# A change to a kernel

A Trainium2 kernel in raw Bass. Each change is traced through the code before it is run; then its result is given, and at the end why.

## The inputs

From the reference program:

~~~python
D_MODEL = 1024
BATCH = 1
SEQ = 512
DEPTH = 2
ATTN_HEADS = 8
ATTN_HEAD_DIM = 64
ATTN_WIDTH = ATTN_HEADS * ATTN_HEAD_DIM
IDX_HEADS = 4
IDX_HEAD_DIM = 64
MAX_TOPK = 256
Q_BLOCK = 128
HGRN_HEADS = 4
HGRN_KEY_DIM = 128
HGRN_VAL_DIM = 128
HGRN_F_WIDTH = HGRN_HEADS * HGRN_KEY_DIM
HGRN_WIDTH = HGRN_HEADS * HGRN_VAL_DIM
HGRN_CHUNK = 64
D_FF = -(-8 * D_MODEL // (3 * 256)) * 256
ROPE_THETA = 10000.0
EPS = 1e-6
IN_WIDTHS = (ATTN_WIDTH, ATTN_WIDTH, ATTN_WIDTH,
             IDX_HEADS * IDX_HEAD_DIM, IDX_HEAD_DIM, IDX_HEADS,
             HGRN_F_WIDTH, HGRN_F_WIDTH, HGRN_WIDTH, HGRN_WIDTH,
             D_MODEL, D_MODEL)
D_IN = sum(IN_WIDTHS)
DEPTH_2 = 1
N_META = 16
GRID_W = 64
HEAD_DIM = 64
A_HEADS = 8
A_KV_HEADS = 2
A_GROUP = A_HEADS // A_KV_HEADS
A_WIDTH = A_HEADS * HEAD_DIM
A_KV_WIDTH = A_KV_HEADS * HEAD_DIM
B_HEADS = 4
B_VDIM = 2 * HEAD_DIM
B_WIDTH = B_HEADS * B_VDIM
MIX_WIDTH = A_WIDTH + B_WIDTH
_drawn_inputs = setup_inputs
def setup_inputs(seed=0):
    out = dict(first_inputs(seed))
    for name, value in second_inputs(seed + 1).items():
        if name != "x":
            out[name + "_2"] = value
    return out
def setup_inputs(seed=0):
    import zlib
    import numpy as np
    out = dict(_drawn_inputs(seed))
    spreads = {}
    factors = {'norm_mix': 4.128,
     'norm_ffn': 3.59,
     'q_norm': 8.0,
     'k_norm': 8.0,
     'hgrn_norm': 8.0,
     'hgrn_lower_bound': 4.838,
     'a_q_norm_g_2': 8.0,
     'a_k_norm_g_2': 8.0,
     'b_lambda_q2_2': 21.706,
     'b_lambda_k2_2': 64.0,
     'meta_tokens_2': 3.763,
     'b_q_norm_g_2': 8.0,
     'b_k_norm_g_2': 8.0,
     'b_lambda_q1_2': 5.399,
     'b_lambda_k1_2': 8.0,
     'b_subln_g_2': 8.0,
     'ffn_norm_g_2': 8.0}
    for name, (base, spread) in spreads.items():
        noise = np.random.default_rng([zlib.crc32(name.encode()), seed]).standard_normal(out[name].shape)
        drawn = base * np.exp(spread * noise) if base else spread * noise
        out[name] = __import__('jax').numpy.asarray(drawn.astype(out[name].dtype))
    for name, factor in factors.items():
        out[name] = (out[name] * factor).astype(out[name].dtype)
    return out
~~~

## The kernel

This version passes the check below. Parts that the changes do not touch are left out, as marked.

~~~python
from contextlib import ExitStack
import numpy as np
import concourse.bass as bass
from concourse import mybir
F32 = mybir.dt.float32
F32R = mybir.dt.float32r
I32 = mybir.dt.int32
ACT = mybir.ActivationFunctionType
ALU = mybir.AluOpType
AX = mybir.AxisListType
P = 128
D = 1024
T = 512
KT = D // P
TB = T // P
LAYERS = 2
# ... lines 17 to 22 left out
AH, AD = 8, 64
IH = 4
HH = 4
WSLOTS = 6
# ... lines 27 to 41 left out
META = 16
TM = T + META
L2 = LAYERS
GRID = 64
R2_NAMES = ("qa0", "qa1", "qa2", "qa3", "qb0", "qb1", "qb2", "qb3", "ka0", "kb0", "kb1", "kb2", "kb3", "mk")
C2_COSA, C2_SINA, C2_COSB, C2_SINB = (TM * i for i in range(4))
C2_W = 4 * TM
R0, Q0 = 11 * LAYERS, 8 * LAYERS
# ... lines 50 to 66 left out
def weight_plan():
    chunks, tiles, ready, midway = [], [], {}, [0]
    def tile(name, bank, chunk_end=True):
        tiles.append((name, bank))
        midway[0] += not chunk_end
        ready[name] = ("w_used", len(chunks)) if chunk_end else ("acc_ready", midway[0])
# ... lines 73 to 95 left out
    def second_mixer(l):
        for i, n in enumerate(R2_NAMES[:-1]):
            chunks.append((l, n))
            tile((l, n), i if i < 4 else (i - 4) % 3)
        tile((l, "mk"), 3)
        chunks.append((l, "va"))
        tile((l, "va"), 0)
        tile((l, "vam"), 1)
# ... lines 104 to 111 stand in the diff
        else:
            second_mixer(l)
        for i in range(KT):
            chunks.append((l, f"wo{i}"))
# ... lines 116 to 128 left out
    bank = dict(tiles)
    seq, before, last, used = {}, {}, {}, [0] * NB
    for n, b in tiles:
        before[n], last[b] = last.get(b), n
        seq[n] = used[b]
        used[b] += not counted_apart(n[1])
    index = {n: i for i, n in enumerate(chunks)}
    return chunks, index, ready, bank, seq, before
PAIRS_1 = AH // 2
RELU_BANKS = (6, 7, 4)
SCORE_BANKS = ((3, 7), (1, 2))
TURN_BANKS = ((1, 2), (4, 5))
# ... lines 141 to 146 stand in the diff
    return TB * min(u, PAIRS_A) + 2 * max(0, u - PAIRS_A)
def turn_of(t, odd):
    u, b = divmod(t, TB)
    if u < PAIRS_A:
        return turns_before(u) + b
    return turns_before(u) + b // 2 if b % 2 == odd else None
def program(nc, wst, xin, pos, cst, vec, cst2, meta, gates, out):
    chunks, index, ready, bankof, seq, before = weight_plan()
    ctx = ExitStack()
    with ctx:
        origin = -(-nc.sbuf_base // 32) * 32
        def sbt(name, kb, *dims, dt=F32):
            shape = [P, *dims]
            return nc.alloc_sbuf_tensor_at(name, shape, dt, offset=origin + int(kb * 1024))
        x_sb = sbt("x_sb", 0, KT, T)
        h_hi = sbt("h_hi", 16, KT, T, dt=F32R)
        h_lo = sbt("h_lo", 32, KT, T, dt=F32R)
# ... lines 164 to 171 left out
        WK = 107.25
# ... lines 173 to 210 left out
        xm, sqm = sbt("xm", WK + 98, KT, META), sbt("sqm", WK + 98.5, KT, META)
        hm_hi = sbt("hm_hi", WK + 99, KT, META, dt=F32R)
        hm_lo = sbt("hm_lo", WK + 99.5, KT, META, dt=F32R)
        kc2 = sbt("kc2", WK, C2_W)
        qab, kab = sbt("qab", WK + 9, 8, T), sbt("kab", WK + 25, 5, TM)
        va_sb, vam_sb = sbt("va_sb", WK + 38, 4, P), sbt("vam_sb", WK + 40, P)
        vb_sb, vbm_sb = sbt("vb_sb", WK + 41, 4, T), sbt("vbm_sb", WK + 49, T)
        raw2 = [sbt(f"raw2{i}", WK + 51 + 2 * i, T) for i in range(TURNS)]
        rsq2 = [sbt(f"rsq2{i}", WK + 63 + 2 * i, T) for i in range(2)]
        rrs2 = [sbt(f"rrs2{i}", WK + 67 + 2 * i, T) for i in range(2)]
        rt3, rt4 = sbt("rt3", WK + 71, T), sbt("rt4", WK + 73, T)
# ... lines 222 to 230 stand in the diff
        ps = ctx.enter_context(nc.psum_tensor("ps", [P, 8 * 512], F32))
        def bank(b, lo=0, n=512):
            return ps[:, 512 * b + lo:512 * b + lo + n]
        def relu_tile(u, nk):
# ... lines 235 to 241 stand in the diff
        eps = small[:, 127:128]
        def sem(name):
            return ctx.enter_context(nc.semaphore(name))
# ... lines 245 to 248 left out
        w_used = sem("w_used")
# ... lines 250 to 268 left out
        rrs_ready = sem("rrs_ready")
        rope_done = sem("rope_done")
# ... lines 271 to 310 left out
        ysp_hi = sem("ysp_hi")
        ysp_lo = sem("ysp_lo")
# ... lines 313 to 332 left out
        s2_ready = sem("s2_ready")
        nm2_ready = sem("nm2_ready")
        e2_ready = sem("e2_ready")
# ... lines 336 to 342 left out
        tm_taken = sem("tm_taken")
        vz_clear = sem("vz_clear")
        vz_ready = sem("vz_ready")
# ... lines 346 to 351 stand in the diff
        yb_ready = sem("yb_ready")
        blk = ctx.enter_context(nc.Block())
        def complete(name):
            kind, value = ready[name]
            return (w_used if kind == "w_used" else acc_ready), value
        def taken(eng, name):
            l, n = name
            if n.startswith(("wo", "dn")):
                kind, i = n[:2], int(n[2])
                if i in tail(l, kind) and n[-1] != "b":
                    eng.wait_ge(x_half, l + 1)
                else:
                    eng.wait_ge(x_new, 8 * (2 * l + (kind == "dn")) + i + 1)
            elif n.startswith("ph"):
                eng.wait_ge(stage_used, 8 * l + int(n[2:]) + 1)
            elif n[0] == "g" and n[1].isdigit():
                eng.wait_ge(gs_ready, FT * l + int(n[1:]) + 1)
            elif n.startswith("u"):
                eng.wait_ge(act_ready, FT * l + int(n[1:]) + 1)
            else:
                eng.wait_ge(acc_free[bankof[name]], seq[name] + 1)
        def chain(eng, s):
            n = [0]
            def step(ins):
                n[0] += 1
                ins.then_inc(s, 1)
                return n[0]
            def after(k):
                eng.wait_ge(s, k)
            return step, after
        @blk.sync
        def _(eng):
# ... lines 384 to 391 left out
            with eng.Fori(1, rounds) as r:
                for s in range(WSLOTS):
                    eng.wait_ge(w_used, r * WSLOTS + (s + 1 - WSLOTS))
                    load(r * WSLOTS + s, s)
            for c in range(rounds * WSLOTS, len(chunks)):
                eng.wait_ge(w_used, c - WSLOTS + 1)
# ... lines 398 to 403 left out
        def _(eng):
# ... lines 405 to 428 left out
            def splits(lo, hi):
                first, last = -(-lo // WSLOTS), hi // WSLOTS
# ... lines 431 to 450 left out
        def _(eng):
# ... lines 452 to 466 left out
            def acc(name):
                eng.wait_ge(*complete(name))
                return bank(bankof[name])
            def free(ins, name):
                ins.then_inc(acc_free[bankof[name]], 1)
# ... lines 472 to 491 left out
            def normalise(n):
                square(n, 7, 0)
                for half, cols in enumerate(HALVES):
# ... lines 495 to 497 left out
                    for j in range(KT):
# ... lines 499 to 501 left out
                        eng.activation(h_hi[:, j, cols], htb[j % 2][:, cols], ACT.Copy).then_inc(hi_ready, 1)
            def scaled_top(n, j):
                if n == 2 * L2 + 1:
                    eng.wait_ge(w_used, index[(L2, "wo7")] + 1)
# ... lines 506 to 508 left out
                eng.activation(h_hi[:, j, :], x_sb[:, j, :], ACT.Copy, scale=vecs[:, g:g + 1]).then_inc(hi_ready, 1)
            def norm_behind(n):
# ... lines 511 to 526 left out
                eng.activation(bank(6), rstd[:, :], ACT.Copy).then_inc(rstd_ready, 1)
# ... lines 528 to 532 left out
                def tile(r, s):
                    eng.wait_ge(gs_ready, r * 2 + (FT * l + s + 1))
                    eng.activation(fs[s][:, :], fs[s][:, :], ACT.Silu).then_inc(silu_ready, 1)
                    eng.wait_ge(act_ready, r * 2 + (FT * l + s + 1))
                    eng.activation(a_hi[:, bass.ds(r * 2 + s, 1), :].rearrange("p o t -> p (o t)"), ft[s][:, :], ACT.Copy)\
                       .then_inc(act_top, 1)
# ... lines 539 to 541 left out
            def head_norm_2(r):
                w = 5 * META if R2_NAMES[r] == "mk" else T
                eng.wait_ge(rms_ready, Q0 + r + 1)
                if r >= 2:
                    eng.wait_ge(rope_done, R0 + r - 1)
                after(step(eng.activation(rrs2[r % 2][:, 0:w], bank(6 + r % 2, 0, w), ACT.Ln, scale=1.0 / AD, bias=eps)))
                eng.activation(rrs2[r % 2][:, 0:w], rrs2[r % 2][:, 0:w], ACT.Exp, scale=-0.5).then_inc(rrs_ready, 1)
            for l in range(LAYERS):
# ... lines 550 to 553 left out
                eng.activation(rope_sin, sin_t[:, :], ACT.Copy).then_inc(sin_ready, 1)
                for r, n in enumerate(("ik", "iq0", "iq1")):
                    a = acc((l, n))
                    if r == 0:
                        iw_rows = slice(AD, AD + IH)
                        eng.activation(iwt[iw_rows, :], a[iw_rows, :], ACT.Copy, scale=1.0 / 16).then_inc(iw_ready, 1)
# ... lines 560 to 562 left out
                eng.wait_ge(rope_done, 11 * l + 1)
                eng.dma_start(iqk[AD:P, 0, :], iqk[0:AD, 0, :]).then_inc(ik_dma, 16)
                def qk_copy(i):
# ... lines 566 to 568 left out
                    if r >= TURNS:
                        eng.wait_ge(rope_done, 11 * l + r - TURNS + 1)
# ... lines 571 to 579 left out
                def qk_norm(i):
# ... lines 581 to 583 left out
                    eng.activation(dst, dst, ACT.Exp, scale=-0.5).then_inc(rrs_ready, 1)
# ... lines 585 to 601 left out
                def results(p):
                    eng.wait_ge(y_ready, 4 * l + p + 1)
                    eng.activation(ya[:, p, :], bank(6), ACT.Copy).then_inc(y_taken, 1)
# ... lines 605 to 611 left out
                def turned(p):
                    for b in range(TB):
# ... lines 614 to 616 left out
                        eng.activation(pt_sb[0][:, 0:b + 1, b * P:(b + 1) * P],
                                       bank(TURN_BANKS[b % 2][0], 0, NKEYS[b]).rearrange("p (k q) -> p k q", q=P),
                                       ACT.Copy).then_inc(t_taken[0], 1)
# ... lines 620 to 682 left out
                def split_y(i):
# ... lines 684 to 686 left out
                    eng.activation(h_hi[:, i, :], src, ACT.Copy).then_inc(ysp_hi, 1)
                for h in range(HH):
# ... lines 689 to 691 left out
                    eng.activation(cross[h % 2][:, :], bank(2 + 2 * (h % 2), 0, 768), ACT.Copy).then_inc(cross_taken, 1)
                    gate_step(9 + h)
                    if h == HH - 1:
                        eng.wait_ge(w_used, index[(l, "gate15")] + 1)
# ... lines 696 to 712 left out
                def fetch(i):
# ... lines 714 to 716 left out
                    elif i == 0:
                        eng.wait_ge(gate_out[0], 128 * (l + 1))
                        eng.wait_ge(gate_out[1], 128 * (l + 1))
                        eng.wait_ge(ysp_lo, 8 * (l + 1))
# ... lines 721 to 729 left out
                for i in range(KT):
# ... lines 731 to 733 left out
                    eng.activation(m_hi[:, i, :], mt[i % 2][:, :], ACT.Copy).then_inc(m_top, 1)
# ... lines 735 to 752 left out
            for r in range(len(R2_NAMES)):
                n = (L2, R2_NAMES[r])
                w = 5 * META if n[1] == "mk" else T
                if n[1] == "mk":
                    acc(n)
                    eng.activation(kmt[0:META, :], ps[0:META, 3 * 512:3 * 512 + 5 * P], ACT.Copy).then_inc(kmt_ready, 1)
                    eng.wait_ge(mk_ready, 1)
                    a = bank(5)
                else:
                    a = acc(n)
                if r >= TURNS:
                    eng.wait_ge(rope_done, R0 + r - TURNS + 1)
                free(eng.activation(raw2[r % TURNS][:, 0:w], a[:, 0:w], ACT.Copy), n)
                taken(eng, n)
                exchange(R0 + r, raw2[r % TURNS], w)
                if r >= 2:
                    eng.wait_ge(rms_ready, Q0 + r - 1)
# ... lines 770 to 772 left out
            head_norm_2(len(R2_NAMES) - 1)
            free(eng.activation(va_sb[:, :, :].rearrange("p a b -> p (a b)"), acc((L2, "va")), ACT.Copy), (L2, "va"))
            eng.wait_ge(vz_clear, 1)
            eng.activation(vmz[0:META, 0:AD], acc((L2, "vam"))[0:META, 0:AD], ACT.Copy).then_inc(vz_ready, 1)
# ... lines 777 to 785 stand in the diff
                    eng.wait_ge(tm_ready, u - 1)
                for i in range(2):
                    s, col = 2 * t + i, 8 * (u % 2) + 2 * b + i
                    eng.wait_ge(nm2_ready, s + 1)
                    eng.activation(pe[u % 2][:, 2 * b + i, :], score_tile(u, i), ACT.Exp,
                                   bias=small[:, col:col + 1], accum_out=small[:, 16 + col:17 + col])\
                       .then_inc(e2_ready, 1)
            def turned(t):
# ... lines 794 to 800 left out
                eng.activation(pt2[0][:, :, b * P:(b + 1) * P], bank(4).rearrange("p (k q) -> p k q", q=P),
                               ACT.Copy).then_inc(t2_taken[0], 1)
            def turned_meta(u):
                rows = 2 * META if u < PAIRS_A else META
                eng.wait_ge(tm_ready, u + 1)
# ... lines 806 to 811 stand in the diff
                h = u - PAIRS_A
                if h:
                    eng.wait_ge(ysp_lo, 8 * L2 + 4 + h)
# ... lines 815 to 820 stand in the diff
                eng.activation(ors2[:, :], ors2[:, :], ACT.Exp, scale=-0.5).then_inc(ors2_ready, 1)
            def result_split(h):
                eng.wait_ge(yb_ready, h + 1)
                eng.activation(h_hi[:, 4 + h, :], osb2[:, :], ACT.Copy).then_inc(ysp_hi, 1)
            eng.wait_ge(rope_done, R0 + len(R2_NAMES))
            for t in range(STEPS + LAG + TB):
# ... lines 827 to 831 left out
                if b == 1 and u > PAIRS_A:
                    result_norm(u - 1 - PAIRS_A)
                if b == 2 and u > PAIRS_A:
                    result_split(u - 1 - PAIRS_A)
                if 0 <= t - LAG < STEPS:
# ... lines 837 to 842 stand in the diff
        def _(eng):
            step, after = chain(eng, vstep)
            step(eng.memset(small[:, :], 1.0))
# ... lines 846 to 850 left out
            def acc(name):
                eng.wait_ge(*complete(name))
                return bank(bankof[name])
            def norm(n, between={}):
                g = V_NORM + 8 * n
                for half, cols in enumerate(HALVES):
                    eng.wait_ge(rstd_ready, rstd_before(n) + half + 1)
                    done = tiles_before(n) + 8 * half
                    for j in range(KT + 1):
# ... lines 860 to 864 left out
                        if j:
                            i = j - 1
                            eng.wait_ge(hi_ready, done + i + 1)
                            eng.tensor_tensor(h_lo[:, i, cols], htb[i % 2][:, cols], h_hi[:, i, cols].bitcast(F32),
                                              ALU.subtract).then_inc(h_ready, 1)
                        if half == 0 and j in between:
                            between[j]()
            def scaled_rest(n, j):
                g = V_NORM + 8 * n + j
                eng.wait_ge(hi_ready, tiles_before(n) + j + 1)
                eng.scalar_tensor_tensor(h_lo[:, j, :], x_sb[:, j, :], vecs[:, g:g + 1], h_hi[:, j, :].bitcast(F32),
                                         ALU.mult, ALU.subtract).then_inc(h_ready, 1)
# ... lines 877 to 890 left out
            def tables():
# ... lines 892 to 895 left out
                eng.tensor_tensor(lbv[2], b1, lbv[0], ALU.subtract).then_inc(tab_done, 1)
# ... lines 897 to 948 left out
            def ffn(l):
                chunk0 = index[(l, "g0")]
                eng.wait_ge(rstd_ready, rstd_before(2 * l + 1) + 1)
                def tile(r, s):
                    b = bankof[(l, f"g{s}")]
                    eng.wait_ge(w_used, r * 4 + (chunk0 + 2 * s + 1))
                    eng.tensor_tensor(fs[s][:, :], bank(b), rstd[:, :], ALU.mult).then_inc(gs_ready, 1)
                    eng.wait_ge(silu_ready, r * 2 + (FT * l + s + 1))
                    eng.tensor_tensor(fs[s][:, :], fs[s][:, :], bank(6), ALU.mult).then_inc(gsr_ready, 1)
                    eng.wait_ge(w_used, r * 4 + (chunk0 + 2 * s + 2))
                    eng.wait_ge(gsr_ready, r * 2 + (FT * l + s + 1))
                    eng.tensor_tensor(ft[s][:, :], fs[s][:, :], bank(bankof[(l, f"u{s}")]), ALU.mult)\
                       .then_inc(act_ready, 1)
                    i = bass.ds(r * 2 + s, 1)
                    eng.wait_ge(act_top, r * 2 + (FT * l + s + 1))
                    eng.tensor_tensor(a_lo[:, i, :].rearrange("p o t -> p (o t)"), ft[s][:, :],
                                      a_hi[:, i, :].rearrange("p o t -> p (o t)").bitcast(F32), ALU.subtract)\
                       .then_inc(act_split, 1)
# ... lines 967 to 985 left out
            def rope_2(r):
                n = R2_NAMES[r]
                taken(eng, (L2, n))
                if r:
                    eng.wait_ge(rope_done, R0 + r)
# ... lines 991 to 1002 left out
                eng.wait_ge(rot_dma[(R0 + r) % TURNS], 32 * ((R0 + r) // TURNS + 1))
# ... lines 1004 to 1009 left out
                eng.wait_ge(rrs_ready, Q0 + r + 1)
                if n == "mk":
                    v6 = lambda t: t[:, 0:5 * META].rearrange("p (k t) -> p k t", t=META)
                    ins = eng.tensor_tensor(kab[:, :, T:TM], v6(rt3), v6(rrs2[r % 2]), ALU.mult)
                elif n[0] == "k":
                    ins = eng.tensor_tensor(kab[:, int(n[2]) + (n[1] == "b"), 0:T], rt3[:, :], rrs2[r % 2][:, :],
                                            ALU.mult)
                else:
                    ins = eng.scalar_tensor_tensor(qab[:, int(n[2]) + 4 * (n[1] == "b"), :], rt3[:, :], AD ** -0.5,
                                                   rrs2[r % 2][:, :], ALU.mult, ALU.mult)
                ins.then_inc(rope_done, 1)
            def maxima(t):
                u, b = divmod(t, TB)
                for i in range(2):
                    col = 8 * (u % 2) + 2 * b + i
                    eng.wait_ge(s2_ready, 2 * t + i + 1)
# ... lines 1026 to 1032 left out
            def difference(t):
                u, b = divmod(t, TB)
                if u < PAIRS_A:
                    return
                c, x = 8 * (u % 2) + 2 * b, pe[u % 2]
                eng.wait_ge(p1_ready, t - TB * PAIRS_A + 1)
                eng.scalar_tensor_tensor(x[:, 2 * b, :], x[:, 2 * b, :], small[:, 32 + c:33 + c], x[:, 2 * b + 1, :],
                                         ALU.mult, ALU.add).then_inc(wb_ready, 1)
            def turned(t):
# ... lines 1042 to 1045 left out
                eng.wait_ge(t2_ready[1], n + 1)
                if u and b == (0 if u < PAIRS_A else 1):
                    eng.wait_ge(y2_ready, u)
                eng.tensor_copy(pt2[1 if u < PAIRS_A else 0][:, :, b * P:(b + 1) * P],
# ... lines 1050 to 1057 stand in the diff
                   .then_inc(yb_ready, 1)
            for l in range(LAYERS):
                if l:
                    step(eng.tensor_copy(bias_t[:, 0:P], causal))
# ... lines 1062 to 1071 left out
                def rope(r):
# ... lines 1073 to 1075 left out
                    taken(eng, name)
                    if l or r:
                        eng.wait_ge(rope_done, 11 * l + r)
# ... lines 1079 to 1094 left out
                    if r < 3:
                        rows = slice(0, AD if r == 0 else P)
                        eng.tensor_tensor(dst[rows, :], rope_cos[rows, :], rt2[rows, :], ALU.add).then_inc(rope_done, 1)
                    else:
                        after(step(eng.tensor_tensor(rope_cos, rope_cos, rt2[:, :], ALU.add)))
                        eng.wait_ge(rrs_ready, 8 * l + i + 1)
                        eng.tensor_tensor(dst, rope_cos, dst, ALU.mult).then_inc(rope_done, 1)
# ... lines 1102 to 1107 left out
                for u in range(12):
# ... lines 1109 to 1114 left out
                    else:
                        eng.wait_ge(relu_used, 12 * l + u)
                        ins = eng.scalar_tensor_tensor(score[:, b - 1, 0:nk], relu_tile(u, nk), w,
# ... lines 1118 to 1196 left out
                def halves(v, j):
# ... lines 1198 to 1200 left out
                def exponent(j):
# ... lines 1202 to 1204 left out
                    if j <= LEVELS:
# ... lines 1206 to 1209 left out
                        eng.tensor_tensor(xb, bb, ref, ALU.subtract).then_inc(lvd, 1)
# ... lines 1211 to 1254 left out
                def lower_y(i):
                    eng.wait_ge(ysp_hi, 8 * l + i + 1)
                    src = ya[:, i, :] if i < 4 else yh[:, i - 4, :]
                    eng.tensor_tensor(h_lo[:, i, :], src, h_hi[:, i, :].bitcast(F32), ALU.subtract).then_inc(ysp_lo, 1)
# ... lines 1259 to 1270 left out
                for i in range(KT):
                    eng.wait_ge(gate_act, 2 * (8 * l + i + 1))
                    a = acc((l, f"pa{i}"))
                    eng.tensor_tensor(mt1[:, :], a, stage[i % 2][0][:, :], ALU.mult)\
                       .then_inc(acc_free[bankof[(l, f"pa{i}")]], 1)
                    a = acc((l, f"ph{i}"))
                    eng.tensor_tensor(mt2[:, :], a, stage[i % 2][1][:, :], ALU.mult).then_inc(stage_used, 1)
                    taken(eng, (l, f"pa{i}"))
                    taken(eng, (l, f"ph{i}"))
                    eng.tensor_tensor(mt[i % 2][:, :], mt1[:, :], mt2[:, :], ALU.add).then_inc(m_ready, 1)
                    eng.wait_ge(m_top, 8 * l + i + 1)
                    eng.tensor_tensor(m_lo[:, i, :], mt[i % 2][:, :], m_hi[:, i, :].bitcast(F32), ALU.subtract)\
# ... lines 1283 to 1285 left out
                if l == LAYERS - 1:
                    meta_norm()
                add_residual(2 * l + 1, l, "dn")
# ... lines 1289 to 1296 stand in the diff
                if t < STEPS:
                    maxima(t)
# ... lines 1299 to 1305 stand in the diff
                if b == 2 and u > PAIRS_A:
                    result_lower(u - 1)
                if 0 <= t - LAG < STEPS:
# ... lines 1309 to 1313 left out
        def _(eng):
            def begin(name):
                if before[name] is not None:
                    taken(eng, before[name])
                return bank(bankof[name])
            def product(o, w_h, w_l, x_h, x_l, first, final, tokens_stationary=False):
                terms = ((w_l, x_h), (w_h, x_l), (w_h, x_h))
                for i, (w, x) in enumerate(terms):
                    if tokens_stationary:
                        w, x = x, w
                    m = eng.matmul(o, w, x, start=first and i == 0, stop=final and i == 2)
                return m
            def weights(c, k, w=P):
                s = c % WSLOTS
                return w_hi[s][:, k * w:(k + 1) * w], w_lo[s][:, k * w:(k + 1) * w]
            def chunk(name):
                c = index[name]
                eng.wait_ge(w_ready, 2 * c + 2)
                return c
            def half_chunk(name):
# ... lines 1334 to 1336 left out
            def gemm(name, x_h=h_hi, x_l=h_lo):
# ... lines 1338 to 1343 left out
                m.then_inc(w_used, 1)
            def gemm_first(names, n):
                cs = [chunk(x) for x in names]
                os = [begin(x) for x in names]
                for half, cols in enumerate(HALVES):
                    for k in range(KT):
# ... lines 1350 to 1352 left out
                        for c, o in zip(cs, os):
                            m = product(o[:, cols], *weights(c, k), h_hi[:, k, cols], h_lo[:, k, cols],
                                        k == 0, k == KT - 1)
                            if half and k == KT - 1:
                                m.then_inc(w_used, 1)
            def gemm_tokens(l, n, then=None):
                for c4 in range(4):
                    c = half_chunk((l, f"{n}{c4}"))
                    for t in range(TB):
                        o = begin((l, f"{n}{t}")) if c4 == 0 else bank(t)
                        for j in range(2):
# ... lines 1364 to 1366 left out
                            toks = slice(t * P, (t + 1) * P)
                            m = product(o, *weights(c, j, 512), h_hi[:, k, toks], h_lo[:, k, toks],
                                        k == 0, k == KT - 1, True)
                        if t == TB - 1:
                            m.then_inc(w_used, 1)
# ... lines 1372 to 1393 left out
            def wide(l, i, r):
                for n in "gu":
# ... lines 1396 to 1406 left out
                    m.then_inc(w_used, 1)
            def ffn(l):
                cs = [chunk((l, n)) for n in ("g0", "u0")]
                os = [begin((l, n)) for n in ("g0", "u0")]
                for k in range(KT):
# ... lines 1412 to 1414 left out
                    for c, o in zip(cs, os):
                        m = product(o, *weights(c, k), h_hi[:, k, :], h_lo[:, k, :], k == 0, k == KT - 1)
                        if k == KT - 1:
                            m.then_inc(w_used, 1)
# ... lines 1419 to 1426 left out
                for n in range(KT - len(tail(l, "dn"))):
                    o = begin((l, f"dn{n}"))
                    for k in range(FT):
# ... lines 1430 to 1437 left out
                        if i % 8 == 7:
                            m.then_inc(w_used, 1)
# ... lines 1440 to 1445 left out
                for n in tail(l, "dn"):
                    for half, cols in enumerate(HALVES):
                        o = begin((l, f"dn{n}" + ("b" if half else "")))[:, 0:HALF]
                        for k in range(FT):
# ... lines 1450 to 1454 left out
                            if half and i % 8 == 7:
                                m.then_inc(w_used, 1)
                        if not half:
                            m.then_inc(acc_ready, 1)
            for l in range(LAYERS):
# ... lines 1460 to 1468 left out
                def head_sums(r):
                    i = r - 3
                    eng.wait_ge(rsq_ready, 8 * l + i + 1)
                    if i >= 2:
                        eng.wait_ge(rrs_ready, 8 * l + i - 1)
# ... lines 1474 to 1476 left out
                rows = slice(AD, AD + IH)
# ... lines 1478 to 1482 left out
                eng.wait_ge(rope_done, 11 * l + 3)
# ... lines 1484 to 1486 left out
                for u in range(12):
                    b, h = 1 + u // 4, u % 4
                    rows = slice(64 * (h % 2), 64 * (h % 2) + 64)
                    if u >= 3:
                        eng.wait_ge(relu_used, 12 * l + u - 2)
                    eng.matmul(relu_tile(u, NKEYS[b]), iqk[rows, 1 + h // 2, b * P:(b + 1) * P],
                               iqk[rows, 0, 0:NKEYS[b]], start=True, stop=True).then_inc(is_ready, 1)
                    if u in range(2, 2 + KT):
                        k = u - 2
                        m = product(q3, *weights(c, k), h_hi[:, k, :], h_lo[:, k, :], k == 0, k == KT - 1)
                        if k == KT - 1:
                            m.then_inc(w_used, 1)
# ... lines 1499 to 1503 left out
                def scores(p):
                    for n in range(8):
# ... lines 1506 to 1514 left out
                        rows = slice(64 * i, 64 * i + 64)
                        eng.matmul(bank(SCORE_BANKS[b % 2][i], 0, NKEYS[b]), q_sb[rows, p, b * P:(b + 1) * P],
                                   k_sb[rows, p, 0:NKEYS[b]], start=True, stop=True).then_inc(s_ready, 1)
                for i in range(4):
                    gemm((l, f"f{i}"))
                eng.wait_ge(rope_done, 11 * (l + 1))
                eng.wait_ge(rrs_ready, 8 * (l + 1))
                def values(p):
# ... lines 1523 to 1526 left out
                    for kb in range(TB):
                        for i in range(2):
                            h, rows = 2 * p + i, slice(64 * i, 64 * i + 64)
# ... lines 1530 to 1620 left out
                def projected(i, half):
                    c = chunk((l, f"pr{i}"))
                    o = begin((l, f"{('pa', 'ph')[half]}{i}"))
                    for k in range(4):
                        kk = 4 * half + k
                        eng.wait_ge(ysp_lo, 8 * l + kk + 1)
                        m = product(o, *weights(c, kk), h_hi[:, kk, :], h_lo[:, kk, :], k == 0, k == 3)
                    m.then_inc(w_used if half else acc_ready, 1)
# ... lines 1629 to 1639 left out
                for k in range(KT):
                    eng.wait_ge(m_split, 8 * l + k + 1)
                    for c, o in zip(cs, os):
                        m = product(o, *weights(c, k), m_hi[:, k, :], m_lo[:, k, :], k == 0, k == KT - 1)
                        if k == KT - 1:
                            m.then_inc(w_used, 1)
# ... lines 1646 to 1650 left out
            def meta_keys(i, name):
# ... lines 1652 to 1655 left out
                m.then_inc(w_used, 1)
            def head_sums_2(r):
                w = 5 * META if R2_NAMES[r] == "mk" else T
                eng.wait_ge(rsq_ready, Q0 + r + 1)
                if r >= 2:
                    eng.wait_ge(rrs_ready, Q0 + r - 1)
# ... lines 1662 to 1677 left out
            name = (L2, "va")
            c, o = chunk(name), begin(name)
            for t in range(TB):
                for k in range(KT):
                    product(bank(0, t * P, P), *weights(c, k), h_hi[:, k, t * P:(t + 1) * P], h_lo[:, k, t * P:(t + 1) * P],
# ... lines 1683 to 1685 left out
                elif t == 2:
                    eng.wait_ge(kmt_ready, 1)
                    for j in range(5):
                        m = eng.transpose(bank(5, META * j, META), kmt[0:META, j * P:(j + 1) * P],
                                          ident[0:META, 0:META])
                    m.then_inc(mk_ready, 1)
            begin((L2, "vam"))
            for k in range(KT):
                m = product(bank(1, 0, P)[0:META, :], *weights(c, k), hm_hi[:, k, :], hm_lo[:, k, :],
# ... lines 1695 to 1733 stand in the diff
                    eng.wait_ge(wa_ready, 2 * t + 2)
                else:
                    eng.wait_ge(wb_ready, t - TB * PAIRS_A + 1)
                for i in range(2):
                    n = turn_of(t, i)
                    if n is None:
                        continue
                    if n:
                        eng.wait_ge(t2_taken[i], n)
                    row, at = (2 * b + i, META * i) if u < PAIRS_A else (2 * b, 0)
                    for kb in range(TB):
                        m = eng.transpose(bank(4 + i, kb * P, P), pe[u % 2][:, row, at + kb * P:at + (kb + 1) * P], ident)
                    m.then_inc(t2_ready[i], 1)
            def transposes_meta(u):
                if u > PAIRS_A:
                    eng.wait_ge(ors2_ready, u - PAIRS_A)
                elif u:
                    eng.wait_ge(tm_taken, u)
                w = 2 * META if u < PAIRS_A else META
                flat = pe[u % 2][:, :, :].rearrange("p r k -> p (r k)")
                for b in range(TB):
                    at = 2 * b * TM + T
                    m = eng.transpose(bank(6, b * P, P)[0:w, :], flat[:, at:at + w], ident)
                m.then_inc(tm_ready, 1)
            def values(u):
                for i in range(2):
# ... lines 1760 to 1769 stand in the diff
                if u < PAIRS_A:
                    rows = [slice(64 * i, 64 * i + 64) for i in range(2)]
                    for kb in range(TB):
                        for i in range(2):
                            eng.matmul(ps[rows[i], 512 * 7:512 * 8], va_sb[:, kb, rows[i]], pt2[i][:, kb, :],
                                       start=kb == 0, stop=False)
                    for i in range(2):
                        m = eng.matmul(ps[rows[i], 512 * 7:512 * 8], vmz[0:2 * META, rows[i]], ptm[0:2 * META, :],
                                       start=False, stop=True)
                else:
                    cols = slice((u - PAIRS_A) * P, (u - PAIRS_A + 1) * P)
                    for kb in range(TB):
                        eng.matmul(bank(7), vb_sb[:, kb, cols], pt2[0][:, kb, :], start=kb == 0, stop=False)
                    m = eng.matmul(bank(7), vbm_sb[0:META, cols], ptm[0:META, :], start=False, stop=True)
# ... lines 1784 to 1787 left out
            eng.wait_ge(rope_done, R0 + len(R2_NAMES))
            eng.wait_ge(rrs_ready, Q0 + len(R2_NAMES))
            for t in range(STEPS + LAG + 1):
# ... lines 1791 to 1793 left out
                if b == 0 and u:
                    values(u - 1)
                if 0 <= t - LAG < STEPS:
# ... lines 1797 to 1802 stand in the diff
            cs = [chunk((L2, f"wo{i}")) for i in range(4)]
            for k in range(KT):
                if k == 2:
                    o_square_2(HH - 1)
                eng.wait_ge(ysp_lo, 8 * L2 + k + 1)
                for i in range(4):
                    m = product(bank(i), *weights(cs[i], k), h_hi[:, k, :], h_lo[:, k, :], k == 0, k == KT - 1)
                    if k == KT - 1:
                        m.then_inc(w_used, 1)
# ... lines 1812 to 1818 left out
A_ORDER = np.arange(AH * AD).reshape(2, 4, AD).transpose(1, 0, 2).reshape(-1)
def weight_stream(w_in, w_pa, w_ph, w_out, w_ffn_in, w_ffn_out, w_in_2, w_out_2, w_gate_2, w_up_2, w_down_2):
# ... lines 1821 to 1824 left out
    for c, (l, name) in enumerate(chunks):
# ... lines 1826 to 1831 left out
        elif kind in ("q", "k", "iq"):
# ... lines 1833 to 1835 left out
        elif kind in ("v", "hv", "vb"):
            out[c] = tiles_of(w[2 * P * n:2 * P * (n + 1)], slice(off[kind], off[kind] + 512))
        elif kind in off:
# ... lines 1839 to 1842 left out
        elif kind == "wo":
            rows = np.concatenate([A_ORDER, np.arange(512, 1024)]) if l == L2 else np.arange(1024)
# ... lines 1845 to 1873 left out
def constants_2():
# ... lines 1875 to 1879 left out
    rows, cols = np.floor(t / GRID).astype(np.float32), (np.arange(T) % GRID).astype(np.float32)
# ... lines 1881 to 1883 left out
    for at, ang in ((C2_COSA, axial), (C2_COSB, line)):
# ... lines 1885 to 1900 left out
    for at, g in ((V_AQ, aq), (V_AK, ak), (V_BQ, bq), (V_BK, bk)):
# ... lines 1902 to 1929 left out
~~~

## The check

Each version is built for the chip and then run in the instruction-level simulator with its race detector on. The run must end, and the outputs must be finite and agree with the reference within bounds. A version can fail by a data race, a semaphore race, a deadlock, NaN or inf, wrong values, a read of memory that it has not written, or a refusal by the build. The simulator fills memory that was never written with NaN and refuses most reads of bytes that still belong to an earlier tile.

## Change 1, to the kernel above

~~~diff
--- before.py
+++ after.py
@@ -104,8 +104,8 @@
         for c in range(4):
             chunks.append((l, f"vb{c}"))
         for t in range(TB):
-            tile((l, f"vb{t}"), t, False)
-        tile((l, "vbm"), 7)
+            tile((l, f"vb{t}"), 3, False)
+        tile((l, "vbm"), 3)
     for l in range(LAYERS + 1):
         if l < L2:
             first_mixer(l)
@@ -141,6 +141,9 @@
 UNITS = 8
 PAIRS_A = 4
 STEPS = TB * UNITS
+KEPT = 3
+VB_FILLS = {t: (1 + i, ks) for i, first in enumerate((0, 3, 7, 11))
+            for t, ks in zip(range(first, first + 3), (range(0, 3), range(3, 6), range(6, 8)))}
 LAG = 2
 LAM_INIT = 0.8 - 0.6
 def turns_before(u):
@@ -222,9 +225,11 @@
         rot2 = [sbt(f"rot2{i}", WK + 75 + 2 * i, T) for i in range(TURNS)]
         kmt = sbt("kmt", WK + 87, 5 * P)
         pe = [sbt(f"pe{i}", WK + 51 + 17 * i, 8, TM) for i in range(2)]
-        pt2 = [sbt("pt2a", WK + 85, 4, T), sbt("pt2b", 24, 4, T)]
+        pt2 = [sbt("pt2a", WK + 85, 4, T), sbt("pt2b", WK, 4, T)]
         ptm, osb2 = sbt("ptm", WK + 93, T), sbt("osb2", WK + 95, T)
         vmz = sbt("vmz", WK + 40.5, P)
+        kam = sbt("kam", WK + 35.5, 2 * META)
+        kept = [sbt(f"kept{i}", 96 + 2 * i, T) for i in range(KEPT)]
         osq2, ors2 = sbt("osq2", WK, T), sbt("ors2", WK + 2, T)
         posi = sbt("posi", WK, T, dt=I32)
         ang, kk, rr, rc = (sbt(f"ang{i}", WK + 2 + 2 * i, T) for i in range(4))
@@ -235,7 +240,7 @@
             return bank(RELU_BANKS[u % 3], 0, nk)
         rope_cos, rope_sin = bank(4), bank(5)
         def score_tile(u, i):
-            at = 0 if i == 0 else 1024 - META + 512 if u < PAIRS_A else 1024
+            at = 0 if i == 0 else 1024 - META if u < PAIRS_A else 1024
             return ps[:, at:at + TM]
         ones, ident, block, causal = (kc[:, P * i:P * i + P] for i in range(4))
         inv = kc[:, C_INV:C_INV + 1]
@@ -346,6 +351,8 @@
         vz_dma = sem("vz_dma")
         y2_ready = sem("y2_ready")
         y2_taken = sem("y2_taken")
+        y2_kept = sem("y2_kept")
+        kam_ready = sem("kam_ready")
         osq2_ready = sem("osq2_ready")
         oms2_ready = sem("oms2_ready")
         ors2_ready = sem("ors2_ready")
@@ -777,9 +784,12 @@
             free(eng.activation(vam_sb[0:META, :], acc((L2, "vam"))[0:META, 0:P], ACT.Copy), (L2, "vam"))
             taken(eng, (L2, "vam"))
             eng.dma_start(vmz[META:2 * META, AD:P], vam_sb[0:META, AD:P]).then_inc(vz_dma, 16)
-            for t in range(TB):
-                free(eng.activation(vb_sb[:, t, :], acc((L2, f"vb{t}")), ACT.Copy), (L2, f"vb{t}"))
-            free(eng.activation(vbm_sb[0:META, :], acc((L2, "vbm"))[0:META, :], ACT.Copy), (L2, "vbm"))
+            def values_out(n):
+                if n < TB:
+                    free(eng.activation(vb_sb[:, n, :], acc((L2, f"vb{n}")), ACT.Copy), (L2, f"vb{n}"))
+                else:
+                    free(eng.activation(vbm_sb[0:META, :], acc((L2, "vbm"))[0:META, :], ACT.Copy), (L2, "vbm"))
+            values_out(0)
             def exps(t):
                 u, b = divmod(t, TB)
                 if u >= 2 and b == 0:
@@ -806,6 +816,9 @@
                 eng.activation(ptm[0:rows, :], bank(6)[0:rows, :], ACT.Copy).then_inc(tm_taken, 1)
             def result(u):
                 eng.wait_ge(y2_ready, u + 1)
+                if u < KEPT:
+                    eng.activation(kept[u][:, :], bank(7), ACT.Copy).then_inc(y2_kept, 1)
+                    return
                 if u < PAIRS_A:
                     eng.activation(h_hi[:, u, :], bank(7), ACT.Copy).then_inc(ysp_hi, 1)
                     return
@@ -815,6 +828,10 @@
                 eng.activation(osb2[:, :], bank(7), ACT.Copy).then_inc(y2_taken, 1)
                 eng.wait_ge(y2_taken, h + 1)
                 eng.activation(osq2[:, :], osb2[:, :], ACT.Square).then_inc(osq2_ready, 1)
+            def kept_split(u):
+                eng.wait_ge(w_used, index[(L2, "vb3")] + 1)
+                eng.wait_ge(y2_kept, u + 1)
+                eng.activation(h_hi[:, u, :], kept[u][:, :], ACT.Copy).then_inc(ysp_hi, 1)
             def result_norm(h):
                 eng.wait_ge(oms2_ready, h + 1)
                 after(step(eng.activation(ors2[:, :], bank(6), ACT.Ln, scale=1.0 / P, bias=eps)))
@@ -837,6 +854,10 @@
                     turned(t - LAG)
                     if b == TB - 1:
                         turned_meta(u)
+                if t in VB_FILLS and VB_FILLS[t][1][-1] == KT - 1:
+                    values_out(VB_FILLS[t][0])
+                if 0 <= t - TB * PAIRS_A + 1 < KEPT:
+                    kept_split(t - TB * PAIRS_A + 1)
             norm_behind(2 * L2 + 1)
             ffn(L2)
         @blk.vector
@@ -1050,8 +1071,8 @@
                                 bank(5).rearrange("p (k q) -> p k q", q=P)).then_inc(t2_taken[1], 1)
             def result_lower(u):
                 eng.wait_ge(ysp_hi, 8 * L2 + u + 1)
-                eng.tensor_tensor(h_lo[:, u, :], bank(7) if u < PAIRS_A else osb2[:, :], h_hi[:, u, :].bitcast(F32),
-                                  ALU.subtract).then_inc(ysp_lo, 1)
+                y = kept[u][:, :] if u < KEPT else bank(7) if u < PAIRS_A else osb2[:, :]
+                eng.tensor_tensor(h_lo[:, u, :], y, h_hi[:, u, :].bitcast(F32), ALU.subtract).then_inc(ysp_lo, 1)
             def result_scaled(h):
                 eng.wait_ge(ors2_ready, h + 1)
                 eng.scalar_tensor_tensor(osb2[:, :], osb2[:, :], small[:, 53:54], ors2[:, :], ALU.mult, ALU.mult)\
@@ -1289,8 +1310,14 @@
             norm(2 * L2, second_half(L2 - 1))
             eng.wait_ge(in2_dma, 32)
             eng.memset(vmz[0:2 * META, :], 0.0).then_inc(vz_clear, 1)
+            clear = step(eng.memset(kam[:, :], 0.0))
             for r in range(len(R2_NAMES)):
                 rope_2(r)
+            after(clear)
+            eng.wait_ge(rope_done, R0 + len(R2_NAMES))
+            for i in range(2):
+                rows = slice(64 * i, 64 * i + 64)
+                eng.tensor_copy(kam[rows, META * i:META * (i + 1)], kab[rows, 0, T:TM]).then_inc(kam_ready, 1)
             for t in range(STEPS + LAG + TB):
                 if 0 < t <= STEPS:
                     inverse_sums(t - 1)
@@ -1299,7 +1326,9 @@
                 if 0 < t <= STEPS:
                     difference(t - 1)
                 u, b = divmod(t - LAG, TB)
-                if b == 0 and 0 < u <= PAIRS_A:
+                if 0 <= t - TB * PAIRS_A + 1 < KEPT:
+                    result_lower(t - TB * PAIRS_A + 1)
+                if b == 0 and u == PAIRS_A:
                     result_lower(u - 1)
                 if b == 1 and u > PAIRS_A:
                     result_scaled(u - 1 - PAIRS_A)
@@ -1695,39 +1724,42 @@
                             k == 0, k == KT - 1, True)
             m.then_inc(w_used, 1)
             head_sums_2(13)
-            for c4 in range(4):
-                c = chunk((L2, f"vb{c4}"))
-                for t in range(TB + 1):
-                    if c4 == 0 and t == TB:
-                        eng.wait_ge(rrs_ready, Q0 + 14)
-                    if c4 == 0:
-                        begin((L2, f"vb{t}" if t < TB else "vbm"))
-                    for j in range(2):
-                        k = 2 * c4 + j
-                        toks = slice(t * P, (t + 1) * P)
-                        o, xh, xl_ = (bank(t), h_hi[:, k, toks], h_lo[:, k, toks]) if t < TB else \
-                            (bank(7)[0:META, :], hm_hi[:, k, :], hm_lo[:, k, :])
-                        m = product(o, *weights(c, j, 512), xh, xl_, k == 0, k == KT - 1, True)
-                    if t == TB:
+            def values_in(n, ks):
+                if ks[0] == 0:
+                    begin((L2, f"vb{n}" if n < TB else "vbm"))
+                toks = slice(n * P, (n + 1) * P)
+                o, xh, xl_ = (bank(3), h_hi[:, :, toks], h_lo[:, :, toks]) if n < TB else \
+                    (bank(3)[0:META, :], hm_hi, hm_lo)
+                for k in ks:
+                    c = (half_chunk, chunk)[k % 2]((L2, f"vb{k // 2}"))
+                    m = product(o, *weights(c, k % 2, 512), xh[:, k, :], xl_[:, k, :], k == 0, k == KT - 1, True)
+                    if n == TB and k % 2:
                         m.then_inc(w_used, 1)
-                    elif c4 == 3:
+                    elif n < TB and k == KT - 1:
                         m.then_inc(acc_ready, 1)
+            values_in(0, range(KT))
             def scores_2(t):
                 u, b = divmod(t, TB)
                 if t == 0:
-                    for i in range(TB):
-                        taken(eng, (L2, f"vb{i}"))
+                    taken(eng, (L2, "va"))
+                    taken(eng, (L2, "vam"))
+                    eng.wait_ge(kam_ready, 2)
+                elif t == TB * PAIRS_A:
+                    taken(eng, (L2, "vbm"))
                 eng.wait_ge(e2_ready, 2 * t) if t else None
                 keys = 0 if u < PAIRS_A else 1 + u - PAIRS_A
-                for part in (slice(0, T), slice(T, TM)):
-                    for i in range(2):
-                        rows = slice(64 * i, 64 * i + 64)
-                        metas_first = i == 1 and u < PAIRS_A
-                        at = part.start if not metas_first else 0 if part.start else META
-                        o = score_tile(u, i)[:, at:at + part.stop - part.start]
-                        m = eng.matmul(o, qab[rows, u, b * P:(b + 1) * P], kab[rows, keys, part], start=True, stop=True)
-                        if part.start:
-                            m.then_inc(s2_ready, 1)
+                q = qab[:, u, b * P:(b + 1) * P]
+                halves = [slice(64 * i, 64 * i + 64) for i in range(2)]
+                for i, rows in enumerate(halves):
+                    at = META if i and u < PAIRS_A else 0
+                    eng.matmul(score_tile(u, i)[:, at:at + T], q[rows], kab[rows, keys, 0:T], start=True, stop=True)
+                if u < PAIRS_A:
+                    o = bank(1).rearrange("p (n m) -> p n m", m=META)[:, 0:T // META:T // META - 1, :]
+                    eng.matmul(o, q, kam[:, :], start=True, stop=True).then_inc(s2_ready, 2)
+                else:
+                    for i, rows in enumerate(halves):
+                        eng.matmul(score_tile(u, i)[:, T:TM], q[rows], kab[rows, keys, T:TM], start=True, stop=True)\
+                           .then_inc(s2_ready, 1)
             def transposes(t):
                 u, b = divmod(t, TB)
                 if u < PAIRS_A:
@@ -1760,10 +1792,11 @@
                     eng.wait_ge(t2_taken[i], turns_before(u + 1))
                 eng.wait_ge(tm_taken, u + 1)
                 if u == 0:
-                    taken(eng, (L2, "vbm"))
                     eng.wait_ge(vz_ready, 1)
                     eng.wait_ge(vz_dma, 16)
-                elif u <= PAIRS_A:
+                elif u <= KEPT:
+                    eng.wait_ge(y2_kept, u)
+                elif u == PAIRS_A:
                     eng.wait_ge(ysp_lo, 8 * L2 + u)
                 else:
                     eng.wait_ge(y2_taken, u - PAIRS_A)
@@ -1797,6 +1830,8 @@
                     transposes(t - LAG)
                     if b == TB - 1:
                         transposes_meta(u)
+                if t in VB_FILLS:
+                    values_in(*VB_FILLS[t])
                 if b == 1 and PAIRS_A < u < UNITS:
                     o_square_2(u - 1 - PAIRS_A)
             eng.wait_ge(e2_ready, 2 * STEPS)
~~~

### Trace

1. Hunks in order.
- Plan: vb0..vb2 and vbm move to bank 3, where vb3 already was.
- Constants: `KEPT`, and `VB_FILLS` for t = 0-2, 3-5, 7-9, 11-13.
- SBUF: pt2b moves from 24 to WK; new kam at WK+35.5 and kept at 96..102.
- `score_tile` (i=1, u<4) starts at 1008 instead of 1520. New semaphores are y2_kept and kam_ready.
- ScalarE: `values_out`, kept copies of bank 7, `kept_split`.
- VectorE: kam built; `result_lower` for u=0..2 moved to t=15..17.
- TensorE: `values_in` interleaved, one meta matmul in bank 1, changed waits in `scores_2` and `values`.

2. Space. kab takes 5·528·4 = 10560 bytes, so it ends at WK+35.3125. kam takes 128 bytes from WK+35.5, and va_sb starts at WK+38. pt2b spans WK..WK+8: it overlaps kc2 (8448 bytes), osq2 and ors2, and stops before qab at WK+9. The owner of 96..102 is in omitted lines, so kept cannot be settled from the print.

3. Does pt2b meet a live kc2 or osq2? VectorE writes pt2b in `turned(0)`, after `wait_ge(rope_done, R0 + len(R2_NAMES))`, when the rope products are done. pt2[1] serves only u<4. osq2 is first written for u=4 after `wait_ge(y2_ready, u + 1)`, meaning 5. values(3) precedes values(4) on TensorE, where matmuls complete in program order. Both overlaps are ordered.

4. Bank 3. `values_in(0)` begins behind mk, the previous bank-3 tile. ScalarE copies bank 3 to kmt before freeing mk. vb1 begins at t=0 behind vb0, and `values_out(0)` stands before the ScalarE loop. vb1 ends at t=2 and is taken at ScalarE t=2; vb2 begins at t=3. vb3 runs t=7..9. vbm begins at t=11, ends at t=13 and is taken at t=13. For t<16 the scores use columns 0..1535, so banks 0 to 2. At t=16 the second tile reaches 1536..1551 in bank 3, behind `taken(eng, (L2, "vbm"))`.

5. Counts. acc_ready rises at k=7 for n=0..3, in plan order. w_used rises four times, at odd k of n=4, matching four chunks, and vbm's ready value is the fourth. All four chunks stay resident until t=11..13 in six slots, leaving two slots for wo0 and wo1. Could the engine that splits weights wait for a third slot before attention work that TensorE needs at t=2? The `splits(lo, hi)` calls and the producer of wa_ready are left out. This stays an open deadlock risk, not a shown one.

6. Meta matmul. `[:, 0:T // META:T // META - 1, :]` is 0:32:31, so blocks 0 and 31, columns 0..15 and 496..511 of bank 1. These are absolute columns 512..527 and 1008..1023. Tile 0 covers 0..527; tile 1 covers 1008..1535 with its main part at 1024, inside bank 2. kam holds rows 0..63 in columns 0..15 and rows 64..127 in 16..31; the rest is zero from the memset, so full-height q gives each head its own product. While u < PAIRS_A only this matmul writes bank 1, so its start flag clears no other open group. Moving size 32 matches output 2×16. Nothing printed shows the builder requiring equal ranks.

7. Are kam bytes ready? The memset is followed by `after(clear)`; the copies wait for all rope_done; scores at t=0 wait for `kam_ready` 2. s2_ready gains 2 at once: at t=0 both waits, 1 and 2, open, at t=15 both 31 and 32. The earlier main parts complete first on the same queue. The Trainium skill's overview lists compute semaphores as moving by 1; the print shows no builder check refusing 2, so this is a small residual risk.

8. Bank 1 now belongs to both score tiles. Can VectorE's maximum over tile 1 overlap ScalarE's exponential of tile 0? The exponential waits for `nm2_ready` s+1 only. The lines that read and increment inside `maxima` are omitted, but a per-head increment would leave those reads unordered. The Trainium skill's "PSUM — Partial Sum Buffer" counts reads against reads in one bank and quadrant as collisions. ScalarE reaches its 16 bank-1 columns last, VectorE reads its 16 first, so simultaneous access would be narrow. TensorE's next write waits for `e2_ready` 2t, so no write meets a reader. A checker counting only conflicts with a write would be silent; one counting unordered reads would object.

9. kept path. values(1), (2), (3) wait y2_kept 1, 2, 3, so bank 7 is drained before reuse. values(4) waits ysp_lo 8·L2+4. `kept_split(0..2)` runs at t=15, 16, 17; result(3) needs values(3), issued at t=18. VectorE lowers 0, 1, 2 at t=15..17 and 3 at t=18, so the increments stay in order. h_hi[0] is overwritten only after w_used for vb3, whose last increment is on the last vbm matmul; no projection still reads h_hi or h_lo.

10. Does VectorE's stop at t=15 close a cycle? It waits for kept_split(0), behind ScalarE's `turned(13)`. That needs `transposes(13)`, which needs VectorE's `turned(12)`, done at t=14. inverse_sums(14) and maxima(15) precede the stop. At t=17 ScalarE also needs transposes_meta(3), behind transposes(15), which needs VectorE's `turned(14)` from t=16. No cycle appears in printed lines.

11. Removed waits. The four vb waits at t=0 gave way to vbm at t=16; ScalarE frees vb0..vb3 first, so vb_sb and vbm_sb are complete before values(4). va and vam are waited on at t=0. Bank 7 no longer holds vbm, and its head sums are covered by the retained `rrs_ready` Q0+14 wait. Old pt2b no longer covers h_hi[4..7], which later projections need, and that fits the move.

12. Weighing. No certain fault follows from the printed lines. The riskiest new access is the shared bank 1: its overwrite is closed by `eng.wait_ge(e2_ready, 2 * t)`, its two readers are not. After it come the hidden order of weight splits (deadlock) and the hidden owner of 96..102. The forecast is a pass, with a bank conflict as the leading alternative.

Verdict before the run: it passes the check (chance of passing: 62 in 100).

### Result

The version failed with a data race.

~~~text
PsumBankConflict: PSUM bank conflict (core 0): Activation READ(ps) and the earlier DVE READ(ps) both use PSUM bank 1, partitions 0-31, and nothing orders them: the earlier instruction is DVE instruction #1266 and engine Activation is only synchronized with DVE instructions through #1265.
Prior Instruction I-5100 : DVE TensorReduce wait:S[s2_ready]>=2 out=[dt.float32@small_75_set+1:[[128, 128], [1, 1]]] in=[dt.float32@ps_set+1008:[[4096, 128], [1, 528]]] op=AluOpType.max axis=AxisListType.X negate=True  update:S[nm2_ready]++1
Current Instruction I-2564 : ACT Activation wait:S[nm2_ready]>=1 out=[dt.float32@pe0_172_set:[[4224, 128], [1, 528]], dt.float32@small_75_set+16:[[128, 128], [1, 1]]] in=[dt.float32@ps_set:[[4096, 128], [1, 528]], dt.float32@small_75_set:[[128, 128], [1, 1]], 1, 0] func=ActivationFunctionType.Exp  update:S[e2_ready]++1
~~~

## Trying a fix

Step 8 found this: DVE #1266 is tile 1's maximum from `ps` column 1008, while Activation I-2564 reads tile 0's 528 columns after `nm2_ready` 1. Bank 1 serves both. The exponential must wait for both maxima at u < PAIRS_A; keeping the layout preserves the shared meta matmul.

~~~diff
--- before.py
+++ after.py
@@ -797,5 +797,5 @@
                 for i in range(2):
                     s, col = 2 * t + i, 8 * (u % 2) + 2 * b + i
-                    eng.wait_ge(nm2_ready, s + 1)
+                    eng.wait_ge(nm2_ready, 2 * t + 2 if u < PAIRS_A else s + 1)
                     eng.activation(pe[u % 2][:, 2 * b + i, :], score_tile(u, i), ACT.Exp,
                                    bias=small[:, col:col + 1], accum_out=small[:, 16 + col:17 + col])\
~~~

At count 2t+2 both VectorE reads precede either exponential. TensorE then waits for `e2_ready`, so the next step's writes and maxima follow both exponentials. From t=16 the tiles lie in banks 0-1 and 2-3, so the old count suffices. The wait adds no cycle in printed lines, because both maxima need only the scores. Hidden weight splits, the owner of 96..102 and left-out lines of `maxima` remain risks that the early stop may have hidden. Chance of passing: 80 in 100.

The patched version passed the check.

The run confirms that waiting for 2t + 2 at `u < PAIRS_A` clears the conflict and that no second fault was hidden in the simulator; the patched version was not run on a chip. It cures the fault and keeps the whole change. It gives up the overlap of tile 0's exponential with tile 1's maximum. "both maxima need only the scores" guessed at left-out lines of `maxima`.

## Why change 1 failed

The deciding rule is in the Trainium skill's page "PSUM — Partial Sum Buffer": two engines in one bank and quadrant at once collide, read against read included, and disjoint columns do not help.

Before the change, head 1 began at `1024 - META + 512`, column 1520, and occupied banks 2 and 3, while head 0 stayed in banks 0 and 1. That separation made the per-head count in `eng.wait_ge(nm2_ready, s + 1)` enough.

A chip is exposed too: the page gives error 1004 and wrong read data for true overlap. How often the 16-column windows would meet is not run.

The trace in hindsight. Step 8 found the real pair and cited the right page rule, then let it go: "simultaneous access would be narrow" and "A checker counting only conflicts with a write would be silent". The first is a timing estimate, not an ordering. The second leaves the checker's strictness open, although the page counts reads against reads as collisions.

Step 8 also left the increment open, because it stands in left-out lines. The printed wait asks only one count for head 0. Unless that count came after both maxima, head 1's read was unordered, and the matching per-head loop in `maxima` made a per-head count the plain reading.

Step 12 then ranked this open conflict beneath a pass, though the same step said that the overwrite is closed and the two readers are not.

Step 5's deadlock worry and step 7's increment of 2 did not decide: the patched version keeps `VB_FILLS`, the chunk use and `.then_inc(s2_ready, 2)`, and it passed.

To carry over. When PSUM tiles are packed closer, list the banks of every tile and, for each pair of engines that access one in the same 32-partition quadrant, demand a semaphore order between them, reads against reads included; disjoint columns and an unlikely overlap close nothing.
